# A change to a kernel

A Trainium2 kernel in Tile. Each change is traced through the code before it is run; then its result is given, and at the end why.

## The inputs

From the reference program:

~~~python
D_MODEL = 1024
BATCH = 1
SEQ = 512
DEPTH = 1
A_HEADS = 16
A_HEAD_DIM = 64
A_WIDTH = A_HEADS * A_HEAD_DIM
DILATED_PATTERNS = ((128, 1), (512, 4), (2048, 16))
N_BUCKETS = 32
MAX_EXACT = N_BUCKETS // 2
MAX_DISTANCE = 2048
M_HEADS = 4
M_WIDTH = 2 * D_MODEL
M_HEAD_DIM = M_WIDTH // M_HEADS
CONV_K = 4
QKV_BLOCK = 4
CHUNK = 64
EPS = 1e-6
N_IN = 4 * A_WIDTH + 3 * M_WIDTH + 2 * D_MODEL
SPLIT_POINTS = (A_WIDTH, 2 * A_WIDTH, 3 * A_WIDTH, 4 * A_WIDTH, 4 * A_WIDTH + M_WIDTH, 4 * A_WIDTH + 2 * M_WIDTH, 4 * A_WIDTH + 3 * M_WIDTH)
kernel_name = 'hybrid_dilated_attn_mlstm_gated'
_first_inputs = setup_inputs
_narrow_inputs = setup_inputs
~~~

The reference program's inputs, by name, type and shape:

~~~text
x: float32 [1, 512, 1024]
norm_in_g: float32 [1, 1024]
w_in: float32 [1, 1024, 12288]
gate_b: float32 [1, 2048]
conv_w: float32 [1, 4, 2048]
conv_b: float32 [1, 2048]
wq_m: float32 [1, 512, 4, 4]
wk_m: float32 [1, 512, 4, 4]
wv_m: float32 [1, 512, 4, 4]
w_if: float32 [1, 6144, 8]
b_if: float32 [1, 8]
head_norm_g: float32 [1, 2048]
skip_m: float32 [1, 2048]
w_pa: float32 [1, 1024, 1024]
w_pb: float32 [1, 2048, 1024]
w_out: float32 [1, 1024, 1024]
rel_bias: float32 [32, 16]
norm_out_g: float32 [1024]
~~~

## The kernel

This version passes the check below. Lines that stand in the diff are not repeated here, as marked.

~~~python
# ... lines 1 to 3 stand in the diff
import concourse.bass as bass
import concourse.tile as tile
from concourse import mybir
from concourse._compat import with_exitstack
F32 = mybir.dt.float32
F32R = mybir.dt.float32r
I32 = mybir.dt.int32
AF = mybir.ActivationFunctionType
OP = mybir.AluOpType
P = 128
T = 512
NT = T // P
D = 1024
NK = D // P
MW = 2048
NMT = MW // P
HEADS_A = 16
HEADS_M = 4
EPS = 1e-6
NEG = -1.0e30
# ... lines 24 to 54 stand in the diff
        PE.matmul(ps, ll, rh, start=False, stop=last)
    def rsqrt(v, n, name):
        y = small(name + "_y", n)
        t = small(name + "_t", n)
        V.tensor_scalar(y.bitcast(I32), v.bitcast(I32), -0.5, float(0x5F3759DF), op0=OP.mult, op1=OP.add)
        for _ in range(3):
            V.tensor_tensor(t, y, y, op=OP.mult)
            V.tensor_tensor(t, t, v, op=OP.mult)
            V.tensor_scalar(t, t, -0.5, 1.5, op0=OP.mult, op1=OP.add)
            V.tensor_tensor(y, y, t, op=OP.mult)
# ... lines 65 to 77 stand in the diff
        order += [a["win"][CZM + 4 * h + c] for c in range(4)]
        order += [a["wpb"][h, c] for c in range(4)]
    for p in range(HEADS_A // 2):
        if p % 2 == 0:
            order += [a["win"][CV + p], a["win"][CV + p + 1]]
        order += [a["win"][c + p] for c in (CQ, CK, CZA)]
    for d in range(NK):
        order += [a["win"][CG + d], a["win"][CG + NK + d]]
    order += [a["wpa"][d] for d in range(NK)]
# ... lines 87 to 96 stand in the diff
    def weights(ahead=NAHEAD):
        while len(ready) < min(len(order), used[0] + 1 + ahead):
            load_weights()
        used[0] += 1
# ... lines 101 to 107 stand in the diff
        V.tensor_scalar(ms, ss, 1.0 / D, EPS, op0=OP.mult, op1=OP.add)
        r = rsqrt(ms, 1, "rx")
        V.tensor_scalar(xin[t], xin[t], r, None, op0=OP.mult)
        xs.append(xin[t])
    xh, xl = [], []
    for k in range(NK):
        ps = sc_bank("xT")
        for t in range(NT):
            PE.transpose(ps[:, t * P:(t + 1) * P], xs[t][:, k * P:(k + 1) * P], ident)
        h = slot("xh", F32R)[:, :T]
        l = slot("xl", F32R)[:, :T]
        g = pc[:, PC_NG + k:PC_NG + k + 1]
        A.activation(h, ps, AF.Copy, scale=g)
        V.scalar_tensor_tensor(l, ps, g, h.bitcast(F32), op0=OP.mult, op1=OP.subtract)
        xh.append(h)
        xl.append(l)
    def proj_t(name):
        hi, lo = weights()
        ps = mm_bank(name)
        for k in range(NK):
            c = slice(k * P, (k + 1) * P)
            mm3(ps, hi[:, c], lo[:, c], xh[k], xl[k], k == 0, k == NK - 1)
        return ps
    def proj_n(name):
        hl = [weights(), weights(NAHEAD - 1)]
        for t in range(NT):
            ps = mm_bank(name)[:, :256]
            tt = slice(t * P, (t + 1) * P)
            for k in range(NK):
                hi, lo = hl[k // 4]
# ... lines 138 to 151 stand in the diff
        V.tensor_scalar(c, xm[:, 0:T], w(0), half[:, 64 + ct:65 + ct], op0=OP.mult, op1=OP.add)
        for j in range(1, 4):
            V.scalar_tensor_tensor(c, xm[:, j:j + T], w(j), c, op0=OP.mult, op1=OP.add)
        th = slot("cth")[:, :T]
        A.activation(th, c, AF.Tanh)
        V.scalar_tensor_tensor(c, th, 1.0, c, op0=OP.add, op1=OP.mult)
        return c
    def split(src, name, n=T):
        h = slot(name + "h", F32R)[:, :n]
        l = slot(name + "l", F32R)[:, :n]
        A.activation(h, src, AF.Copy)
        V.tensor_sub(l, src, h.bitcast(F32))
        return h, l
    ust = [[slot("ust", F32R)[:, :512].rearrange("p (c m) -> p c m", c=4) for _ in range(4)] for _ in range(2)]
    def fold_gates():
        for m in range(2):
            for q in range(4):
# ... lines 169 to 178 stand in the diff
            u = slot("usum")[:, :128].rearrange("p (c g) -> p c g", c=NMT)
            first = True
            for n in ns:
                for o in range(4):
                    if first:
                        V.tensor_copy(u, wrep[n][:, :, o, :])
                        first = False
                    else:
                        V.tensor_add(u, u, wrep[n][:, :, o, :])
            for q in range(4):
                for g in range(2):
                    src = u[:, 4 * q:4 * q + 4, 4 * g:4 * g + 4]
                    uh = ust[m][q][:, :, 32 * g:32 * g + 4]
                    V.tensor_copy(uh, src)
                    V.tensor_sub(ust[m][q][:, :, 64 + 32 * g:68 + 32 * g], src, uh.bitcast(F32))
    def block_mats(names, h):
# ... lines 195 to 201 stand in the diff
        bq, bk = block_mats(("bqt", "bkt"), h)
        ps = sc_bank("M")
        for c in range(4):
            cc = slice(c * P, (c + 1) * P)
            PE.matmul(ps[:, cc], bk[:, cc], bq[:, cc], start=True, stop=True)
        Mh, Ml = slot("Mh", F32R)[:, :512], slot("Ml", F32R)[:, :512]
        sc = 512.0 ** -0.5
# ... lines 209 to 216 stand in the diff
    for ct in range(NMT):
        h, c = divmod(ct, 4)
        ps = proj_t("xm")
        if c == 0:
            Mh, Ml = fold_qk(h)
            sps = [sc_bank("S") for _ in range(3)]
# ... lines 223 to 234 stand in the diff
        kh, kl = split(ps, "kp")
        mh, ml = split(m[:, 3:], "xm")
        if ct == 0:
            fold_gates()
        for i, (w, x) in enumerate(((1, mh), (1, ml), (0, ch), (0, cl))):
            PE.matmul(gps, ust[w][ct // 4][:, ct % 4, :], x, start=ct == 0 and i == 0,
                      stop=ct == NMT - 1 and i == 3)
        for j in range(NT):
            t0 = j * P
            q0 = min(t0, T - 256)
            b, o = ((0, 0), (1, 0), (2, 0), (2, 256))[j]
            ss = slice(t0, t0 + P)
            mm3(sps[b][:, o:o + T - q0], kh[:, ss], kl[:, ss], ch[:, q0:], cl[:, q0:], c == 0 and j < 3, c == 3 and j != 2)
        if c == 3:
            sr = wide("sraw")
            A.activation(sr[:, 0:512], sps[0], AF.Copy)
            A.activation(sr[:, 512:896], sps[1][:, :384], AF.Copy)
            A.activation(sr[:, 896:1152], sps[2][:, :256], AF.Copy)
            A.activation(sr[:, 1152:1280], sps[2][:, 384:], AF.Copy)
            sraw.append(sr)
    def row(name, dt=F32):
        return slot(name, dt)[:4, :T]
    s1, s2, li, f = row("s1"), row("s2"), row("li"), row("f")
    V.tensor_copy(s2, gps[96:100])
    V.tensor_add(f, gps[32:36], s2)
    V.tensor_scalar(f, f, bif[:, 1:2], None, op0=OP.add)
    V.tensor_copy(s1, gps[64:68])
    V.tensor_add(li, gps[0:4], s1)
    V.tensor_scalar(li, li, bif[:, 0:1], None, op0=OP.add)
    nab, ex, u1, lnu, d1, t1 = (row(n) for n in ("nab", "ex", "u1", "lnu", "d1", "t1"))
    V.scalar_tensor_tensor(nab, f, -1.0, f, op0=OP.mult, op1=OP.min)
    A.activation(ex, nab, AF.Exp)
    V.tensor_scalar(u1, ex, 1.0, None, op0=OP.add)
    A.activation(lnu, u1, AF.Ln)
    V.scalar_tensor_tensor(d1, u1, -1.0, ex, op0=OP.add, op1=OP.subtract)
    V.tensor_scalar(t1, ex, 0.5, -1.0, op0=OP.mult, op1=OP.add)
    V.tensor_mul(d1, d1, t1)
    V.tensor_add(lnu, lnu, d1)
    lf = row("lf")
    V.scalar_tensor_tensor(lf, f, 0.0, lnu, op0=OP.min, op1=OP.subtract)
    ones = row("ones")
    G.memset(ones, 1.0)
    bb, aa, AA, em = row("bb"), row("aa"), row("AA"), row("em")
    V.tensor_tensor_scan(bb, ones, lf, 0.0, op0=OP.mult, op1=OP.add)
    V.tensor_sub(aa, li, bb)
    V.tensor_tensor_scan(AA, aa, aa, 0.0, op0=OP.max, op1=OP.max)
    V.tensor_add(em, bb, AA)
    A.activation(em, em, AF.Exp, scale=-1.0)
    ps = sc_bank("aT")
    for t in range(NT):
# ... lines 285 to 298 stand in the diff
        th = [slot("tho")[:, :T] for _ in range(NT)]
        for c in range(2):
            for t, ps in proj_n("om"):
                A.activation(th[t][:, 256 * c:256 * c + 256], ps, AF.Tanh, scale=0.5)
        return th
    def silu2(ps, name):
        z = slot(name)[:, :T]
        A.activation(z, ps, AF.Tanh, scale=0.5)
        V.scalar_tensor_tensor(z, z, 1.0, ps, op0=OP.add, op1=OP.mult)
        return z
    def head(h):
        bv, = block_mats(("bv",), h)
        ps = sc_bank("Abc")
        PE.matmul(ps, sel[:, h, :], Ah, start=True, stop=False)
        PE.matmul(ps, sel[:, h, :], Al, start=False, stop=True)
        Abc = slot("Abc")[:, :T]
        A.activation(Abc, ps, AF.Copy)
        wh, wl = wide_t("Wh"), wide_t("Wl")
        sr = sraw[h]
        off = (0, 512, 896, 1152)
        for j in range(NT):
            t0 = j * P
            n = T - t0
            aj = aT[:, j, 0, h:h + 1]
            e = slot("E")[:, :n]
            V.scalar_tensor_tensor(e[:, :P], Abc[:, t0:t0 + P], aj, cmask, op0=OP.subtract, op1=OP.max)
            A.activation(e[:, :P], e[:, :P], AF.Exp, scale=-1.0)
            if n > P:
                A.activation(e[:, P:], Abc[:, t0 + P:], AF.Exp, scale=-1.0, bias=aj)
            oo = slice(off[j], off[j] + n)
            V.tensor_mul(e, sr[:, oo], e)
            A.activation(wh[:, oo], e, AF.Copy)
            V.tensor_sub(wl[:, oo], e, wh[:, oo].bitcast(F32))
# ... lines 332 to 338 stand in the diff
            ps = sc_bank("v")
            for c in range(4):
                cc = slice(c * P, (c + 1) * P)
                PE.matmul(ps[:, cc], xm[c][:, s * P:(s + 1) * P], bv[:, cc], start=True, stop=True)
            v1, v2 = slot("vh", F32R)[:, :514], slot("vl", F32R)[:, :514]
            G.memset(v1[:, 512:].bitcast(F32), 1.0)
            G.memset(v2[:, 512:].bitcast(F32), 0.0)
            A.activation(v1[:, :512], ps, AF.Copy)
            V.tensor_sub(v2[:, :512], ps, v1[:, :512].bitcast(F32))
            vh.append(v1)
            vl.append(v2)
        tho = gate_o(h)
        mv = small("mv", 8)
        rr = small("rr", 4)
        us = []
        for t in range(NT):
            pa = pv_bank("num")
            pb = pv_bank("num")
            for j in range(t + 1):
                tt = slice(off[j] + (t - j) * P, off[j] + (t - j + 1) * P)
                mm3(pa[:, :256], wh[:, tt], wl[:, tt], vh[j][:, :256], vl[j][:, :256], j == 0, j == t)
            for j in range(t + 1):
                tt = slice(off[j] + (t - j) * P, off[j] + (t - j + 1) * P)
                mm3(pb[:, :258], wh[:, tt], wl[:, tt], vh[j][:, 256:], vl[j][:, 256:], j == 0, j == t)
            u = tho[t]
            V.scalar_tensor_tensor(u[:, :256], tho[t][:, :256], 1.0, pa[:, :256], op0=OP.add, op1=OP.mult)
            V.scalar_tensor_tensor(u[:, 256:], tho[t][:, 256:], 1.0, pb[:, :256], op0=OP.add, op1=OP.mult)
            V.tensor_scalar(rr[:, t:t + 1], pb[:, 256:257], 2.0, None, op0=OP.mult)
            bs = small("bs", 6)
            V.bn_stats(bs, u)
            V.bn_aggr(mv[:, 2 * t:2 * t + 2], bs)
            us.append(u)
        V.scalar_tensor_tensor(rr, rr, -1.0, rr, op0=OP.mult, op1=OP.max)
        V.scalar_tensor_tensor(rr, aT[:, :, 1, h], 2.0, rr, op0=OP.mult, op1=OP.max)
        V.reciprocal(rr, rr)
        va = small("va", 4)
        V.tensor_mul(va, mv.rearrange("p (t w) -> p t w", w=2)[:, :, 1], rr)
        V.tensor_mul(va, va, rr)
        V.tensor_scalar(va, va, EPS, None, op0=OP.add)
        rs = rsqrt(va, 4, "rh")
        V.tensor_mul(rs, rs, rr)
        for t in range(NT):
            V.tensor_scalar(us[t], us[t], mv[:, 2 * t:2 * t + 1], rs[:, t:t + 1], op0=OP.subtract, op1=OP.mult)
        z = [silu2(proj_t("zm"), "zm") for c in range(4)]
# ... lines 383 to 389 stand in the diff
            ct = 4 * h + c
            ps = sc_bank("hT")
            for t in range(NT):
                PE.transpose(ps[:, t * P:(t + 1) * P], us[t][:, c * P:(c + 1) * P], ident)
            V.scalar_tensor_tensor(sx[c], ps, hs[:, ct:ct + 1], sx[c], op0=OP.mult, op1=OP.add)
            V.tensor_mul(z[c], sx[c], z[c])
            h_, l_ = split(z[c], "y")
            yh.append(h_)
            yl.append(l_)
        for dp in range(4):
            hi, lo = weights()
            for dd in range(2):
                d = 2 * dp + dd
                ps = mm_bank("ym")
                for c in range(4):
                    cc = slice(c * 256 + dd * P, c * 256 + (dd + 1) * P)
                    mm3(ps, hi[:, cc], lo[:, cc], yh[c], yl[c], c == 0, c == 3)
                if h == 0:
                    ym[d] = slot("ymacc")[:, :T]
                    A.activation(ym[d], ps, AF.Copy)
# ... lines 410 to 430 stand in the diff
        if h == 0:
            fr = rel_rows()
    yaf = []
    vv = None
    for p in range(HEADS_A // 2):
        if p % 2 == 0:
            vv = []
            for t, ps in proj_n("va"):
                v = slot("va", F32R)[:, :512].rearrange("p (h w c) -> p h w c", h=4, w=2)
                src = ps.rearrange("p (h c) -> p h c", h=4)
                A.activation(v[:, :, 0, :], src, AF.Copy, scale=0.5)
                V.scalar_tensor_tensor(v[:, :, 1, :], src, 0.5, v[:, :, 0, :].bitcast(F32),
                                       op0=OP.mult, op1=OP.subtract)
                vv.append(v)
        qps = proj_t("qa")
        qh = [slot("qh", F32R)[:, :T] for _ in range(2)]
        ql = [slot("ql", F32R)[:, :T] for _ in range(2)]
        for w in range(2):
            src = qps[64 * w:64 * w + 64]
            for o in (0, 64):
                A.activation(qh[w][o:o + 64], src, AF.Copy, scale=0.125)
            for o in (0, 64):
                V.scalar_tensor_tensor(ql[w][o:o + 64], src, 0.125, qh[w][64 * w:64 * w + 64].bitcast(F32),
                                       op0=OP.mult, op1=OP.subtract)
        kps = proj_t("ka")
        kk = [slot("kk", F32R)[:, :T] for _ in range(2)]
        for w in range(2):
            src = kps[64 * w:64 * w + 64]
            o, o2 = 64 * w, 64 - 64 * w
            A.activation(kk[w][o:o + 64], src, AF.Copy)
            V.tensor_sub(kk[w][o2:o2 + 64], src, kk[w][o:o + 64].bitcast(F32))
        z = silu2(proj_t("za"), "za")
        ya = slot("ya")[:, :T]
        tmp = slot("yt")[:, :T]
# ... lines 465 to 472 stand in the diff
                n = P * (i + 1)
                N = max(n, 256)
                ps = sc_bank("sa")
                qq = slice(i * P, (i + 1) * P)
                PE.matmul(ps[:, :N], qh[w][:, qq], kk[w][:, :N], start=True, stop=False)
                PE.matmul(ps[:, :N], ql[w][:, qq], kk[w][:, :N], start=False, stop=True)
                s = pt[:, P * (i * (i + 1) // 2):][:, :n]
                mx, sm = small("mx", 1), small("sm", 1)
                V.tensor_tensor_reduce(s, ps[:, :n], tb[:, 512 - n:], op0=OP.add, op1=OP.min, scale=-1.0,
                                       scalar=3.0e38, accum_out=mx)
                A.activation(s, s, AF.Exp, scale=-1.0, bias=mx, accum_out=sm)
                V.reciprocal(sm, sm)
                V.tensor_scalar(s, s, sm, None, op0=OP.mult)
                pr.append(s)
            po = pv_bank("pv")
            pth, ptl = wide_t("pTh"), wide_t("pTl")
            off = (0, 512, 896, 1152)
            for j in range(NT):
                t0 = j * P
                q0 = min(t0, T - 256)
                ps = sc_bank("pT")
                for i in range(j, NT):
                    PE.transpose(ps[:, i * P:(i + 1) * P], pr[i][:, t0:t0 + P], ident)
                th, tl = pth[:, off[j]:off[j] + T - q0], ptl[:, off[j]:off[j] + T - q0]
                if q0 < t0:
                    G.memset(th[:, :t0 - q0].bitcast(F32), 0.0)
                    G.memset(tl[:, :t0 - q0].bitcast(F32), 0.0)
                A.activation(th[:, t0 - q0:], ps[:, t0:], AF.Copy)
                V.tensor_sub(tl[:, t0 - q0:], ps[:, t0:], th[:, t0 - q0:].bitcast(F32))
                lv = vv[j][:, 2 * (p % 2) + w].rearrange("p w c -> p (w c)")
                PE.matmul(po[:, q0:], lv, th, start=j == 0, stop=False)
                PE.matmul(po[:, q0:], lv, tl, start=False, stop=j == NT - 1)
            o, o2 = 64 * w, 64 - 64 * w
            A.activation(tmp[o:o + 64], po[o2:o2 + 64], AF.Copy)
            V.tensor_add(ya[o:o + 64], po[o:o + 64], tmp[o:o + 64])
        V.tensor_mul(ya, ya, z)
        yaf.append(ya)
    ga = []
    for d in range(NK):
        for g in range(2):
            ps = proj_t("gate")
            th = slot("thg")[:, :T]
            A.activation(th, ps, AF.Tanh, scale=0.5, bias=hs[:, 32 + 8 * g + d:33 + 8 * g + d])
            if g == 0:
# ... lines 517 to 524 stand in the diff
        hi, lo = weights()
        ps = mm_bank("ya")
        for c in range(NK):
            cc = slice(c * P, (c + 1) * P)
            mm3(ps, hi[:, cc], lo[:, cc], yah[c], yal[c], c == 0, c == NK - 1)
        V.scalar_tensor_tensor(ga[d], ga[d], 1.0, ps, op0=OP.add, op1=OP.mult)
        V.tensor_add(ga[d], ga[d], ym[d])
        h_, l_ = split(ga[d], "mg")
# ... lines 533 to 540 stand in the diff
            wl_ = wide_t("woh"), wide_t("wol")
        else:
            wl_ = None
        pieces = []
        for c in range(2):
            cc = slice(512 * c, 512 * c + 512)
            if wl_ is None:
                pieces.append(split(raw[:, cc], "wo"))
            else:
                A.activation(wl_[0][:, cc], raw[:, cc], AF.Copy)
                V.tensor_sub(wl_[1][:, cc], raw[:, cc], wl_[0][:, cc].bitcast(F32))
                pieces.append((wl_[0][:, cc], wl_[1][:, cc]))
        woh.append([x[0] for x in pieces])
# ... lines 554 to 561 stand in the diff
            ps = mm_bank("out")
            for d in range(NK):
                mm3(ps, mh[d][:, tt], ml[d][:, tt], woh[d][c], wol[d][c], d == 0, d == NK - 1)
            V.scalar_tensor_tensor(xr[:, cc], ps, 0.5, xr[:, cc], op0=OP.mult, op1=OP.add)
            junk = slot("junk")[:, :T]
            A.activation(junk, xr[:, cc], AF.Square, accum_out=sq[:, c:c + 1])
        ms = small("mso", 1)
        V.tensor_add(ms, sq[:, 0:1], sq[:, 1:2])
        V.tensor_scalar(ms, ms, 1.0 / D, EPS, op0=OP.mult, op1=OP.add)
        r = rsqrt(ms, 1, "ro")
# ... lines 572 to 579 stand in the diff
NWIDE = 4
NWT = 4
def _bucket(dist):
    with np.errstate(divide="ignore"):
        d = np.maximum(dist, 16).astype(np.float32) / np.float32(16)
        large = 16 + (np.log(d) / np.float32(math.log(2048 / 16)) * np.float32(16)).astype(np.int32)
    return np.where(dist < 16, dist, np.minimum(large, 31))
def _constants():
    j = np.arange(640)
    dist = 511 - j
    ok = (dist >= 0) & (j < 639)
    count = (ok & (dist <= 128)).astype(np.int64) + (ok & (dist % 4 == 0)) + (ok & (dist % 16 == 0))
    lnmask = np.where(count > 0, np.log(np.maximum(count, 1)), NEG).astype(np.float32)
    b = _bucket(np.clip(dist, 0, 511))
    onehot = (np.arange(32)[:, None] == b[None, :]).astype(np.float32)
    s, t = np.arange(P)[:, None], np.arange(P)[None, :]
    return {
        "onehot": onehot,
        "lnmask": np.ascontiguousarray(np.broadcast_to(lnmask, (16, 640))),
        "ident": np.eye(P, dtype=np.float32),
        "cmask": np.where(t < s, BIG, 0.0).astype(np.float32),
        "sel": np.ascontiguousarray(np.broadcast_to(np.eye(4, dtype=np.float32)[:, :, None], (4, 4, P))),
    }
def _layouts(i):
    def cols(v, n):
        return v.reshape(n, P).T
    w = i["w_in"][0]
    tform = w.reshape(NK, P, 96, P).transpose(2, 1, 0, 3).reshape(96, P, 1024)
    nform = w.reshape(2, 4, P, 48, 256).transpose(3, 0, 2, 1, 4).reshape(96, P, 1024)
    win = tform.copy()
    for c0, c1 in ((CV, CZA), (COM, CG)):
        win[c0:c1] = nform[c0:c1]
    pc = np.concatenate([
        cols(i["norm_in_g"][0], NK),
        i["conv_w"][0].reshape(4, NMT, P).transpose(2, 1, 0).reshape(P, 64),
        cols(i["conv_b"][0], NMT), cols(i["head_norm_g"][0], NMT), cols(i["skip_m"][0], NMT),
        cols(i["gate_b"][0], NMT)], axis=1)
    def blockdiag(m, transposed):
        o = np.zeros((NMT, 32, 4, 32, 4), m.dtype)
        m = m.reshape(NMT, 32, 4, 4)
        for g in range(32):
            o[:, g, :, g, :] = m[:, g].transpose(0, 2, 1) if transposed else m[:, g]
        return o.reshape(HEADS_M, 4, P, P).transpose(0, 2, 1, 3).reshape(HEADS_M, P, 512)
    mats = (i["wq_m"][0], i["wk_m"][0], i["wv_m"][0])
    brow = np.stack([m.reshape(NMT, P, 4).transpose(1, 0, 2) for m in mats], axis=1)
    wrep = np.repeat(i["w_if"][0].reshape(3, NMT, 32, 1, 32), 4, axis=3).reshape(3, NMT, P, 4, 8)
    wrep = wrep.transpose(0, 2, 1, 3, 4)
    return {
        "x": i["x"][0],
        "win": win,
        "wpb": i["w_pb"][0].reshape(4, 4, P, 4, 256).transpose(0, 3, 2, 1, 4).reshape(4, 4, P, 1024),
        "wpa": i["w_pa"][0].reshape(NK, P, NK, P).transpose(2, 1, 0, 3).reshape(NK, P, 1024),
        "w_out": i["w_out"][0],
        "pc": pc,
        "bqt": blockdiag(mats[0], True),
        "bkt": blockdiag(mats[1], True),
        "bv": blockdiag(mats[2], False),
        "brow": brow,
        "wrep": wrep,
        "bif": i["b_if"][0].reshape(2, 4).T,
        "rel_bias": i["rel_bias"],
        "norm_out_g": i["norm_out_g"],
    }
def kernel(**inputs):
    import concourse.bacc as _bacc
    from concourse.bass_utils import run_bass_kernel_spmd as _run
    host = {k: np.asarray(v) for k, v in inputs.items()}
    feeds = {**_layouts(host), **_constants()}
    nc = _bacc.Bacc("TRN2", target_bir_lowering=False, num_devices=1)
    arrays, aps = {}, {}
    for name, v in feeds.items():
        v = np.ascontiguousarray(v)
        arrays[f"in_{name}_dram"] = v
        aps[name] = nc.dram_tensor(f"in_{name}_dram", v.shape, mybir.dt.from_np(v.dtype), kind="ExternalInput").ap()
    out = nc.dram_tensor("out_0_dram", (T, D), F32, kind="ExternalOutput").ap()
    with tile.TileContext(nc) as tc:
        hybrid_layer(tc, aps, out)
    r = _run(nc, [arrays], core_ids=[0])
    return r.results[0]["out_0_dram"].reshape(1, T, D)
~~~

## The check

Each version is built for the chip and then run in the instruction-level simulator with its race detector on. The run must end, and the outputs must be finite and agree with the reference within bounds. A version can fail by a data race, a semaphore race, a deadlock, NaN or inf, wrong values, a read of memory that it has not written, or a refusal by the build. The simulator fills memory that was never written with NaN and refuses most reads of bytes that still belong to an earlier tile. Tile gives a tile its slot at its first write; tiles of one tag take their slots in the order in which the code first writes them, while other ready work may be reordered; a deadlock over slots is found when the kernel is built.

## Change 1, to the kernel above

~~~diff
--- before.py
+++ after.py
@@ -1,3 +1,4 @@
+import heapq
 import math
 from contextlib import ExitStack
 import numpy as np
@@ -24,31 +25,256 @@
 BIG = 1.0e30
 CQ, CK, CV, CZA, CXM, CZM, COM, CG = 0, 8, 16, 24, 32, 48, 64, 80
 PC_NG, PC_CW, PC_CB, PC_HG, PC_SK, PC_GB, PC_N = 0, 8, 72, 88, 104, 120, 136
+class Buf:
+    def __init__(self, make, tag, row, psum=False):
+        self.make, self.tag, self.row, self.psum = make, tag, row, psum
+        self.real, self.left, self.log = None, 0, []
+    def get(self):
+        if self.real is None:
+            self.real = self.make()
+        return self.real
+class View:
+    def __init__(self, buf, shadow, chain=()):
+        self.buf, self.shadow, self.chain = buf, shadow, chain
+    def then(self, f):
+        return View(self.buf, f(self.shadow), self.chain + (f,))
+    def get(self):
+        x = self.buf.get()
+        for f in self.chain:
+            x = f(x)
+        return x
+    def __getitem__(self, key):
+        return self.then(lambda x: x[key])
+    def rearrange(self, *a, **k):
+        return self.then(lambda x: x.rearrange(*a, **k))
+    def to_broadcast(self, s):
+        return self.then(lambda x: x.to_broadcast(s))
+    def bitcast(self, d):
+        return self.then(lambda x: x.bitcast(d))
+    @property
+    def cols(self):
+        return math.prod(self.shadow.shape[1:])
+    def box(self):
+        ap = self.shadow.ap
+        if self.buf.psum:
+            return 0, 1, 0, 1
+        if self.buf.row is None:
+            o = self.shadow.offset
+            return 0, 1, o, o + 1 + sum(s * (n - 1) for s, n in ap)
+        p, f = divmod(self.shadow.offset, self.buf.row)
+        return p, p + ap[0][1], f, f + 1 + sum(s * (n - 1) for s, n in ap[1:])
+class Op:
+    def __init__(self, eng, fn, args, kw, prio):
+        self.eng, self.fn, self.args, self.kw, self.prio = eng, fn, args, kw, prio
+        self.need, self.users, self.allocs = set(), [], []
+        self.ready = 0.0
+class Recorder:
+    ENGINES = ("tensor", "vector", "scalar", "gpsimd", "sync")
+    def __init__(self, nc, base):
+        self.nc, self.base, self.ops = nc, base, []
+        self.caps, self.order = {}, {}
+        self.ahead = 0
+    def engine(self, name):
+        rec = self
+        class Proxy:
+            def __getattr__(self, fn):
+                return lambda *a, **k: rec.add(name, fn, a, k)
+        return Proxy()
+    def buf(self, make, shape, dt, tag=None, cap=1, psum=False, dram=False):
+        steps, s = [], 1
+        for n in reversed(shape):
+            steps.insert(0, [s, n])
+            s *= n
+        shadow = bass.AP(tensor=self.base, offset=0, ap=steps)
+        if dt != F32:
+            shadow = shadow.bitcast(dt)
+        if tag is not None:
+            self.caps[tag] = cap
+        return View(Buf(make, tag, None if dram else s // shape[0], psum), shadow)
+    def add(self, eng, fn, args, kw):
+        op = Op(eng, fn, args, kw, len(self.ops) - self.ahead)
+        ins = [x for x in (*args[1:], *(v for k, v in kw.items() if k != "accum_out")) if isinstance(x, View)]
+        outs = [x for x in (args[0], kw.get("accum_out")) if isinstance(x, View)]
+        for v in ins:
+            self.depend(op, v, False)
+        for v in outs:
+            self.depend(op, v, True)
+        op.bufs = {v.buf for v in (*ins, *outs)}
+        for b in op.bufs:
+            b.left += 1
+        op.cost, op.after = self.cost(op, ins, outs)
+        self.ops.append(op)
+    def depend(self, op, v, write):
+        b, (p0, p1, f0, f1) = v.buf, v.box()
+        if not b.log and b.tag is not None:
+            assert write
+            op.allocs.append(b)
+            self.order.setdefault(b.tag, []).append(b)
+        keep = []
+        for e in b.log:
+            o, w, q0, q1, g0, g1 = e
+            if o is not op and (w or write) and p0 < q1 and q0 < p1 and f0 < g1 and g0 < f1:
+                op.need.add(o)
+                if write and p0 <= q0 and q1 <= p1 and f0 <= g0 and g1 <= f1:
+                    continue
+            keep.append(e)
+        keep.append((op, write, p0, p1, f0, f1))
+        b.log = keep
+    @staticmethod
+    def cost(op, ins, outs):
+        if not outs:
+            return 60, 100
+        out, n = outs[0], outs[0].cols
+        src = ins[0] if ins else out
+        if op.fn == "dma_start":
+            return 60, 0
+        if op.eng == "tensor":
+            if op.fn == "transpose":
+                return 4 * 64 / 2.4 if n > 8 else 27, 250
+            rate = 1 if src.shadow.dtype == F32R else 4
+            if rate == 1 and n < 256:
+                return 213, 250
+            return max(rate * n / 2.4, 213 if rate == 4 else 0), 250
+        if op.eng == "scalar":
+            extra = sum(93 for k in ("scale", "bias") if isinstance(op.kw.get(k), View))
+            extra += 93 if "accum_out" in op.kw else 0
+            return 0.833 * n + (50 if src.buf.psum else 93) + extra, 140
+        if op.eng == "gpsimd":
+            return 2.0 * n + 40 if op.fn != "memset" else 0.9 * n + 30, 140
+        fast = op.fn in ("tensor_scalar", "tensor_copy", "memset") and not src.buf.psum
+        per = 0.52 if fast else 1.04
+        if op.fn in ("bn_stats",):
+            n = src.cols
+        if op.fn == "reciprocal":
+            per = 6.25
+        if op.fn == "tensor_tensor_scan":
+            per = 2.08
+        return per * n + 68, 140
+    def issue(self, reserve):
+        todo = {}
+        for op in self.ops:
+            op.users, op.ready = [], 0.0
+            todo[op] = len(op.need)
+        for op in self.ops:
+            for o in op.need:
+                o.users.append(op)
+        free = dict(self.caps)
+        left = {b: b.left for op in self.ops for b in op.bufs}
+        pending = {t: list(bs) for t, bs in self.order.items()}
+        ready = {e: [] for e in self.ENGINES}
+        idle = {e: 0.0 for e in self.ENGINES}
+        link, hw = 0.0, 0.0
+        events, seq, done = [], 0, []
+        def at(t, kind, what):
+            nonlocal seq
+            seq += 1
+            heapq.heappush(events, (t, seq, kind, what))
+        def room(op):
+            for b in op.allocs:
+                earlier = pending[b.tag].index(b)
+                if free[b.tag] < 1 + min(earlier, reserve.get(b.tag, 1 << 30)):
+                    return False
+            return True
+        for op in self.ops:
+            if not todo[op]:
+                at(0.0, "ready", op)
+        while events:
+            now = events[0][0]
+            while events and events[0][0] <= now:
+                _, _, kind, what = heapq.heappop(events)
+                if kind == "ready":
+                    heapq.heappush(ready[what.eng], (what.prio, id(what), what))
+                elif kind == "free":
+                    free[what.tag] += 1
+            for e in self.ENGINES:
+                if idle[e] > now or not ready[e]:
+                    continue
+                blocked, op = [], None
+                while ready[e]:
+                    x = heapq.heappop(ready[e])
+                    if room(x[2]):
+                        op = x[2]
+                        break
+                    blocked.append(x)
+                    if len(blocked) > 40:
+                        break
+                for x in blocked:
+                    heapq.heappush(ready[e], x)
+                if op is None:
+                    continue
+                for b in op.allocs:
+                    free[b.tag] -= 1
+                    pending[b.tag].remove(b)
+                done.append(op)
+                op.start = now
+                end = now + op.cost
+                idle[e] = end
+                at(end, "idle", e)
+                seen = end + op.after
+                if e == "sync":
+                    shape = next(x.shadow.shape for x in op.args if isinstance(x, View))
+                    hw = max(hw, now) + 450
+                    begin = max(link, hw + 650)
+                    link = begin + max(math.prod(shape) * 4 / 359, 64)
+                    seen = link + 900
+                for u in op.users:
+                    lag = 0 if e == u.eng == "tensor" else op.after
+                    u.ready = max(u.ready, seen if e == "sync" else end + lag)
+                    todo[u] -= 1
+                    if not todo[u]:
+                        at(max(u.ready, now), "ready", u)
+                for b in op.bufs:
+                    left[b] -= 1
+                    if not left[b] and b.tag is not None:
+                        at(seen, "free", b)
+        if len(done) < len(self.ops):
+            return None
+        return max(idle.values()), done
+    def run(self, reserves):
+        best = None
+        for r in reserves:
+            got = self.issue(r)
+            if got is not None and (best is None or got[0] < best[0]):
+                best = got
+        for n,op in enumerate(best[1]):
+            for b in op.allocs:
+                if b.tag=='w1408': print(n,op.start,op.fn,op.prio,b.tag)
+            a = [x.get() if isinstance(x, View) else x for x in op.args]
+            k = {n: x.get() if isinstance(x, View) else x for n, x in op.kw.items()}
+            getattr(getattr(self.nc, op.eng), op.fn)(*a, **k)
+        return best[0]
 @with_exitstack
 def hybrid_layer(ctx, tc, a, out):
     nc = tc.nc
-    V, A, PE, G = nc.vector, nc.scalar, nc.tensor, nc.gpsimd
+    R = Recorder(nc, a["win"].tensor)
+    V, A, PE, G, SP = (R.engine(e) for e in ("vector", "scalar", "tensor", "gpsimd", "sync"))
     cpool = ctx.enter_context(tc.tile_pool(name="const", bufs=1))
     upool = ctx.enter_context(tc.tile_pool(name="slots", bufs=1))
     wpool = ctx.enter_context(tc.tile_pool(name="weights", bufs=1))
     spool = ctx.enter_context(tc.tile_pool(name="small", bufs=1))
     dpool = ctx.enter_context(tc.tile_pool(name="dram", bufs=1, space=bass.MemoryType.DRAM))
     psum = ctx.enter_context(tc.tile_pool(name="psum", bufs=1, space=bass.MemoryType.PSUM))
-    def slot(name, dt=F32, p=P, n=516):
-        return upool.tile([p, n], dt, name=name, tag="u", bufs=NSLOT)
-    def bank(tag, name, bufs):
-        return psum.tile([P, 512], F32, name=name, tag=tag, bufs=bufs)
+    def tile_of(pool, shape, dt, name, tag, cap, psum=False):
+        return R.buf(lambda: pool.tile(shape, dt, name=name, tag=tag, bufs=cap), shape, dt, tag, cap, psum)
+    def slot(name, dt=F32):
+        return tile_of(upool, [P, 516], dt, name, "u", NSLOT)
     def mm_bank(name):
-        return bank("mm", name, 2)
+        return tile_of(psum, [P, 512], F32, name, "mm", 2, True)
     def sc_bank(name):
-        return bank("x", name, 6)
+        return tile_of(psum, [P, 512], F32, name, "x", 6, True)
     pv_bank = sc_bank
-    def wide(name, dt=F32, n=1280):
-        return upool.tile([P, n], dt, name=name, tag="w1280", bufs=NWIDE)
-    def wide_t(name, n=1408):
-        return upool.tile([P, n], F32R, name=name, tag="w1408", bufs=NWT)
+    def wide(name, dt=F32):
+        return tile_of(upool, [P, 1280], dt, name, "w1280", NWIDE)
+    def wide_t(name):
+        return tile_of(upool, [P, 1408], F32R, name, "w1408", NWT)
     def small(name, n):
-        return spool.tile([P, n], F32, name=name, tag=name, bufs=3)
+        return tile_of(spool, [P, 8], F32, name, "small", NSMALL)[:, :n]
+    def const(name, shape, dt=F32):
+        return R.buf(lambda: cpool.tile(shape, dt, name=name), shape, dt)
+    def raw_chunk(name, p=P):
+        return tile_of(wpool, [P, 1024], F32, name, "raw", NRAW)[:p]
+    def dram(name, shape):
+        return R.buf(lambda: dpool.tile(shape, F32, name=name), shape, F32, dram=True)
     def mm3(ps, lh, ll, rh, rl, first, last):
         PE.matmul(ps, lh, rh, start=first, stop=False)
         PE.matmul(ps, lh, rl, start=False, stop=False)
@@ -65,13 +291,13 @@
         return y
     xin = []
     for t in range(NT):
-        xt = wpool.tile([P, D], F32, name="xin", tag="raw", bufs=NRAW)
-        nc.sync.dma_start(xt, a["x"][t * P:(t + 1) * P, :])
+        xt = raw_chunk("xin")
+        SP.dma_start(xt, a["x"][t * P:(t + 1) * P, :])
         xin.append(xt)
-    ident = cpool.tile([P, P], F32, name="ident")
-    nc.scalar.dma_start(ident, a["ident"])
-    pc = cpool.tile([P, PC_N], F32, name="pc")
-    nc.scalar.dma_start(pc, a["pc"])
+    ident = const("ident", [P, P], F32)
+    SP.dma_start(ident, a["ident"])
+    pc = const("pc", [P, PC_N], F32)
+    SP.dma_start(pc, a["pc"])
     order = [a["win"][CXM + c] for c in range(NMT)]
     for h in range(HEADS_M):
         order += [a["win"][COM + 4 * h + c] for c in range(4)]
@@ -87,10 +313,10 @@
     ready = []
     used = [0]
     def load_weights():
-        raw = wpool.tile([P, 1024], F32, name="raw", tag="raw", bufs=NRAW)
-        nc.sync.dma_start(raw, order[len(ready)])
-        hi = wpool.tile([P, 1024], F32R, name="whi", tag="whi", bufs=NHL)
-        lo = wpool.tile([P, 1024], F32R, name="wlo", tag="wlo", bufs=NHL)
+        raw = raw_chunk("raw")
+        SP.dma_start(raw, order[len(ready)])
+        hi = tile_of(wpool, [P, 1024], F32R, "whi", "whi", NHL)
+        lo = tile_of(wpool, [P, 1024], F32R, "wlo", "wlo", NHL)
         A.activation(hi, raw, AF.Copy)
         V.tensor_sub(lo, raw, hi.bitcast(F32))
         ready.append((hi, lo))
@@ -101,7 +327,7 @@
         return ready[used[0] - 1]
     xs = []
     for t in range(NT):
-        sq = wpool.tile([P, 1024], F32, name="sq", tag="whi", bufs=NHL)
+        sq = tile_of(wpool, [P, 1024], F32, "sq", "whi", NHL)
         ss = small("ss", 1)
         A.activation(sq, xin[t], AF.Square, accum_out=ss)
         ms = small("ms", 1)
@@ -138,14 +364,14 @@
                 c = slice((k % 4) * 256, (k % 4 + 1) * 256)
                 mm3(ps, xh[k][:, tt], xl[k][:, tt], hi[:, c], lo[:, c], k == 0, k == NK - 1)
             yield t, ps
-    half = cpool.tile([P, 96], F32, name="half")
+    half = const("half", [P, 96], F32)
     V.tensor_scalar(half[:, 0:80], pc[:, PC_CW:PC_CW + 80], 0.5, None, op0=OP.mult)
-    hs = cpool.tile([P, 48], F32, name="hs")
+    hs = const("hs", [P, 48], F32)
     V.tensor_scalar(hs, pc[:, PC_HG:PC_HG + 48], 0.5, None, op0=OP.mult)
-    cmask = cpool.tile([P, P], F32, name="cmask")
-    nc.scalar.dma_start(cmask, a["cmask"])
-    bif = cpool.tile([4, 2], F32, name="bif")
-    nc.scalar.dma_start(bif, a["bif"])
+    cmask = const("cmask", [P, P], F32)
+    SP.dma_start(cmask, a["cmask"])
+    bif = const("bif", [4, 2], F32)
+    SP.dma_start(bif, a["bif"])
     def conv_silu(xm, ct):
         c = slot("conv")[:, :T]
         w = lambda j: half[:, ct * 4 + j:ct * 4 + j + 1]
@@ -169,10 +395,10 @@
                 G.memset(ust[m][q].bitcast(F32), 0.0)
         wrep = []
         brow = slot("brow")[:, :192].rearrange("p (n c o) -> p n c o", n=3, o=4)
-        nc.scalar.dma_start(brow, a["brow"])
+        SP.dma_start(brow, a["brow"])
         for n in range(3):
             w = slot("wrep")[:, :512].rearrange("p (c o g) -> p c o g", c=NMT, o=4)
-            nc.scalar.dma_start(w, a["wrep"][n])
+            SP.dma_start(w, a["wrep"][n])
             V.tensor_mul(w, w, brow[:, n, :, :, None].to_broadcast([P, NMT, 4, 8]))
             wrep.append(w)
         for m, ns in ((0, (0, 1)), (1, (2,))):
@@ -195,7 +421,7 @@
         out_ = []
         for n in names:
             b = slot(n)[:, :512]
-            nc.sync.dma_start(b, a[n][h])
+            SP.dma_start(b, a[n][h])
             out_.append(b)
         return out_
     def fold_qk(h):
@@ -209,8 +435,8 @@
         A.activation(Mh, ps, AF.Copy, scale=sc)
         V.scalar_tensor_tensor(Ml, ps, sc, Mh.bitcast(F32), op0=OP.mult, op1=OP.subtract)
         return Mh, Ml
-    xmd = dpool.tile([NMT, P, T], F32, name="xmd")
-    sxd = dpool.tile([NMT, P, T], F32, name="sxd")
+    xmd = dram("xmd", [NMT, P, T])
+    sxd = dram("sxd", [NMT, P, T])
     gps = pv_bank("gates")
     sps = None
     sraw = []
@@ -223,12 +449,12 @@
         m = slot("xm")[:, :T + 3]
         G.memset(m[:, 0:3], 0.0)
         A.activation(m[:, 3:], ps, AF.Copy)
-        nc.scalar.dma_start(xmd[ct], m[:, 3:])
+        SP.dma_start(xmd[ct], m[:, 3:])
         xc = conv_silu(m, ct)
         ch, cl = split(xc, "xc")
         s = slot("sx")[:, :T]
         V.tensor_scalar(s, xc, hs[:, 16 + ct:17 + ct], None, op0=OP.mult)
-        nc.scalar.dma_start(sxd[ct], s)
+        SP.dma_start(sxd[ct], s)
         ps = sc_bank("kp")
         cc = slice(c * P, (c + 1) * P)
         mm3(ps, Mh[:, cc], Ml[:, cc], ch, cl, True, True)
@@ -285,14 +511,14 @@
         tt = slice(t * P, (t + 1) * P)
         PE.transpose(ps[:, 8 * t:8 * t + 4], aa[:, tt], ident[:4, :4])
         PE.transpose(ps[:, 8 * t + 4:8 * t + 8], em[:, tt], ident[:4, :4])
-    aT = cpool.tile([P, NT, 2, 4], F32, name="aT")
+    aT = const("aT", [P, NT, 2, 4], F32)
     V.tensor_copy(aT.rearrange("p t w h -> p (t w h)"), ps[:, :32])
     Ah, Al = row("Ah", F32R), row("Al", F32R)
     A.activation(Ah, AA, AF.Copy)
     V.tensor_sub(Al, AA, Ah.bitcast(F32))
-    selr = cpool.tile([4, 4, P], F32, name="selr")
-    nc.scalar.dma_start(selr, a["sel"])
-    sel = cpool.tile([4, 4, P], F32R, name="sel")
+    selr = const("selr", [4, 4, P], F32)
+    SP.dma_start(selr, a["sel"])
+    sel = const("sel", [4, 4, P], F32R)
     V.tensor_copy(sel, selr)
     ym = [None] * NK
     def gate_o(h):
@@ -332,7 +558,7 @@
         xm = []
         for c in range(4):
             x_ = slot("xmr")[:, :T]
-            nc.sync.dma_start(x_, xmd[4 * h + c])
+            SP.dma_start(x_, xmd[4 * h + c])
             xm.append(x_)
         vh, vl = [], []
         for s in range(NT):
@@ -383,7 +609,7 @@
         sx = []
         for c in range(4):
             x_ = slot("sxr")[:, :T]
-            nc.sync.dma_start(x_, sxd[4 * h + c])
+            SP.dma_start(x_, sxd[4 * h + c])
             sx.append(x_)
         yh, yl = [], []
         for c in range(4):
@@ -410,21 +636,21 @@
                 else:
                     V.tensor_add(ym[d], ym[d], ps)
     def rel_rows():
-        onehot = wpool.tile([32, 640], F32, name="onehot", tag="raw", bufs=NRAW)
-        nc.scalar.dma_start(onehot, a["onehot"])
-        relb = cpool.tile([32, HEADS_A], F32, name="relb")
-        nc.scalar.dma_start(relb, a["rel_bias"])
-        lnm = wpool.tile([16, 640], F32, name="lnm", tag="raw", bufs=NRAW)
-        nc.scalar.dma_start(lnm, a["lnmask"])
-        frow = wpool.tile([16, 640], F32, name="frow", tag="raw", bufs=NRAW)
+        onehot = raw_chunk("onehot", 32)[:, :640]
+        SP.dma_start(onehot, a["onehot"])
+        relb = const("relb", [32, HEADS_A], F32)
+        SP.dma_start(relb, a["rel_bias"])
+        lnm = raw_chunk("lnm", 16)[:, :640]
+        SP.dma_start(lnm, a["lnmask"])
+        frow = raw_chunk("frow", 16)[:, :640]
         for c0 in (0, 320):
             ps = sc_bank("frow")[:16, :320]
             PE.matmul(ps, relb, onehot[:, c0:c0 + 320], start=True, stop=True)
             V.tensor_add(frow[:, c0:c0 + 320], ps, lnm[:, c0:c0 + 320])
-        fd = dpool.tile([16, 640], F32, name="fd")
-        nc.scalar.dma_start(fd, frow)
-        fr = dpool.tile([16, P, 640], F32, name="fr")
-        nc.scalar.dma_start(fr, fd[:, None, :].to_broadcast([16, P, 640]))
+        fd = dram("fd", [16, 640])
+        SP.dma_start(fd, frow)
+        fr = dram("fr", [16, P, 640])
+        SP.dma_start(fr, fd[:, None, :].to_broadcast([16, P, 640]))
         return fr
     for h in range(HEADS_M):
         head(h)
@@ -465,8 +691,8 @@
         for w in range(2):
             hd = 2 * p + w
             tb = slot("tb")[:, :512]
-            nc.sync.dma_start(tb, bass.AP(tensor=fr.tensor, offset=fr.offset + hd * P * 640 + 127,
-                                          ap=[[639, P], [1, 512]]))
+            SP.dma_start(tb, fr[hd].then(lambda r: bass.AP(tensor=r.tensor, offset=r.offset + 127,
+                                                           ap=[[639, P], [1, 512]])))
             pt = wide("p")
             pr = []
             for i in range(NT):
@@ -517,8 +743,8 @@
                 ga.append(th)
             else:
                 V.scalar_tensor_tensor(ym[d], th, 1.0, ym[d], op0=OP.add, op1=OP.mult)
-    go = cpool.tile([P, D], F32, name="go")
-    nc.sync.dma_start(go, a["norm_out_g"][None, :].to_broadcast([P, D]))
+    go = const("go", [P, D], F32)
+    SP.dma_start(go, a["norm_out_g"][None, :].to_broadcast([P, D]))
     mh, ml, woh, wol = [], [], [], []
     yah, yal = zip(*[split(y, "ya") for y in yaf])
     for d in range(NK):
@@ -533,8 +759,8 @@
         mh.append(h_)
         ml.append(l_)
     for d in range(NK):
-        raw = wpool.tile([P, 1024], F32, name="raw", tag="raw", bufs=NRAW)
-        nc.sync.dma_start(raw, a["w_out"][d * P:(d + 1) * P, :])
+        raw = raw_chunk("raw")
+        SP.dma_start(raw, a["w_out"][d * P:(d + 1) * P, :])
         if d < 2:
             wl_ = wide("woh", F32R), wide("wol", F32R)
         elif d < 4:
@@ -554,8 +780,8 @@
         wol.append([x[1] for x in pieces])
     for t in range(NT):
         tt = slice(t * P, (t + 1) * P)
-        xr = wpool.tile([P, D], F32, name="xr", tag="raw", bufs=NRAW)
-        nc.sync.dma_start(xr, a["x"][tt, :])
+        xr = raw_chunk("xr")
+        SP.dma_start(xr, a["x"][tt, :])
         sq = small("sq2", 2)
         for c in range(2):
             cc = slice(512 * c, 512 * c + 512)
@@ -572,8 +798,11 @@
         for c in range(2):
             cc = slice(512 * c, 512 * c + 512)
             V.scalar_tensor_tensor(xr[:, cc], xr[:, cc], r, go[:, cc], op0=OP.mult, op1=OP.mult)
-            nc.sync.dma_start(out[tt, cc], xr[:, cc])
-NSLOT = 52
+            SP.dma_start(out[tt, cc], xr[:, cc])
+    with tc.manual_schedule():
+        print("predicted", R.run([{"u": k, "mm": 0, "x": 2, "small": 8} for k in (0, 4, 8, 16, 64)]))
+NSMALL = 40
+NSLOT = 51
 NRAW = 4
 NHL = 4
 NAHEAD = 2
~~~

### Trace

1. Hunks in order.
 - Imports: `heapq` is added.
 - New classes: `Buf`, `View`, `Op` and `Recorder` arrive, and `V, A, PE, G, SP` become proxies. Calls are stored, a modelled schedule picks an order, and `run` emits it.
 - Allocators: `slot`, `mm_bank`, `sc_bank`, `wide`, `wide_t` and `small` now give lazy views. All small tiles move to one tag `small` of `[P, 8]`, `NSMALL = 40`.
 - Loads: every scalar-queue DMA moves to `SP`. `onehot`, `lnm` and `frow` become slices of a `[P, 1024]` raw chunk.
 - DRAM: `xmd`, `sxd`, `fd` and `fr` are views, and `tb` uses `fr[hd].then(...)`.
 - Tail: `with tc.manual_schedule(): ... R.run(...)`. `NSLOT` goes from 52 to 51.

2. Does the space still fit? The sum in bytes per partition, with a slot of 2064 padded to 2080:
 - u: 51*2080 = 106080
 - w1280: 4*5120 = 20480
 - w1408: 4*5632 = 22528
 - raw, whi, wlo: 3*4*4096 = 49152
 - small: 40*32 = 1280
 - constants: ident 512, pc 544, half 384, hs 192, cmask 512, bif 32, aT 128, selr 2048, sel 2048, relb 64, go 4096 = 10560

 The total is 210080, against about 208 KiB. PSUM has mm 2 plus x 6, which is eight banks. Both fit.

3. Does the recorder see every operand? `ins` takes `args[1:]` and all keywords but `accum_out`, so `bias=mx`, `scale=g` and positional scalars such as `rs[:, t:t + 1]` are included. `outs` takes `args[0]` and `accum_out`. Every printed call has its destination first. For `A.activation(s, s, AF.Exp, scale=-1.0, bias=mx, accum_out=sm)`, s, mx and sm are all recorded, s twice. The entry for the op itself is kept because `o is not op` fails. Nothing is missed.

4. Can dropping log entries lose an order? An entry is dropped only after `op.need.add(o)` and only when the new write covers its box. A later access overlapping the old box overlaps the new one, hence depends on the new op and transitively on the old. Strided views such as `v[:, :, 0, :]` give a box larger than the bytes, which only adds edges. For PSUM, `box` returns `0, 1, 0, 1`, so all matmuls into one bank stay in recorded order. In the third S bank, j=2 (c==0, start) precedes j=3 with start False, as recorded. The gates bank over 64 matmuls also keeps start first. The accumulate bits behave as the PSUM page states for the first matmul of a bank.

5. Boxes in SBUF: a `slot` has row 516, and `xm[:, j:j + T]` for j=3 gives offset 3, box f 3..515, which overlaps the copy at 3..515; for j=1 the box overlaps the memset at 0..3 too. For `qh[w][o:o + 64]` with o=64 the offset is 64*516, so divmod gives p=64. Slices of `small` keep row 8. Bitcasts among F32, F32R and I32 keep the element size, so offsets stay valid.

6. DRAM: `xmd[ct]` has offset ct*65536 and extent 65536, so read 4h+c waits only for its own write. `tb`: r.offset + 127 with last element 639*127 + 511 = 81664; plus 127 is 81791, below 81920. For hd=15 the view stays inside `fr`. The real chain applies the same lambda to the real tile slice, giving `fr.offset + hd*P*640 + 127` as before. The edges `fd` write, `fr` write, `tb` read are all logged.

7. First access: `assert write` demands that a tagged buffer be written first. `xm` starts with `G.memset(m[:, 0:3])`, `v1` with its memset, `pt` with the reduce, and `frow` with two halves of 320 before the DMA reads `[:16, :640]`. onehot is written in `[:32, :640]`, and the matmul reads `c0:c0 + 320` only. No unwritten byte is read there. The `half` columns 80 to 95 are never read by the printed lines.

8. Does the emitted order deadlock over slots? In `issue`, a slot is counted free only after `left[b]` reaches zero, meaning every user of the old tile has already been put into `done`. Each new tile therefore finds an old one whose accessors all come earlier in the emitted order. `allocs` are decremented at issue, and `x.get()` creates the tile at exactly that op. Dependencies, slot waits and in-order engine queues all point backward in one list, so no cycle can form, even with all DMAs on one queue.

9. Can `issue` fail for all five reserves, so that `best[1]` raises? With `"u": 64`, an out-of-order allocation needs `free >= 1 + earlier`, so all earlier tiles still fit. raw, whi, wlo, w1280 and w1408 have no entry and get the same rule. u peak in code order:
 - a head holds xh/xl 16, ym 8, xm 4, vh/vl 8, tho 4, Ah and Al, and Abc, bv and E, 45 in all;
 - attention holds 16 + 8 + 8 + 4 + 6 + 3 plus two tb, 47;
 - the ya phase is about 40.

 These are under 51, as far as the printed lines show.

10. The x tag has reserve 2, which is weaker. In the S phase gates 1 and S 3 are held, leaving 2 for kp and M. A later M bank needs `free >= 3` when two or more earlier ones are pending, and its bqt/bkt slots need u room past every tile of the four blocks between. Under `"u": 64` that holds it back, so starvation of S is not reached by a printed path. A `None` for a greedy reserve is skipped by `got is not None`.

11. Search cut-off: `len(blocked) > 40` stops a scan, but the heap is ordered by `prio`, the code order, so the earliest needed load is seen first. For raw loads ready at time zero the earliest raw has earlier=0 and passes once one is free.

12. Emission: `for n,op in enumerate(best[1])` with `{n: ... for n, x in op.kw.items()}` has its own comprehension scope. `op.start` is printed from the last trial only, which is harmless. The `w1408` print is debugging output, and no operand depends on it.

13. Queues: the Sync queue carries plain copies, all fp32 to fp32, so no cast rule applies. The `fr` broadcast is 2048 runs over 16 engines, 128 each, far under 65,535. Ordering between the DMAs `fd` to `fr` to `tb` rests on completion waits that the tile framework places, not on queue order.

14. Values: accumulation chains (`ym`, `u`, conv) are serialized by write edges, so the arithmetic is as before. Engine assignments are unchanged except for DMA.

15. Weighing: no fault was followed to an end. The riskiest new access is the reordered slot reuse across tags, closed by `left[b]` with `free[what.tag] += 1`. The next is the `tb` read of `fr`, closed by its box. What remains is how `manual_schedule` releases slots, on which the Trainium skill does not say; a misfit there would most likely show as a deadlock at build. The forecast is a pass.

Verdict before the run: it passes the check (chance of passing: 73 in 100).

### Result

The version deadlocked.

~~~text
DeadlockException: Deadlock detected!
Tile pTh_939 (needed by I-940, InstMemset from kernel.py::244) is waiting for a slot of tag 'w1408' of pool 'slots' (bufs=4); all of that tag's slots are held by pTh_925, pTh_931, pTl_928, pTl_936.
If the tiles on a line above must be live at the same time, raise bufs= for their tag or give some of them another tag.
  line 884, in kernel: with tile.TileContext(nc) as tc:
~~~

## Trying a fix

The message names `pTh_939`, wanted by the memset I-940, while `pTh_925`, `pTh_931`, `pTl_928` and `pTl_936` hold all four `w1408` slots. `depend` gives `op.allocs` to the first access in code order, for `pTh` the j=0 `A.activation`. At j=3 (t0=384, q0=256) `G.memset` writes `th[:, :128]`, columns 1152 to 1280, which no earlier access touches. Its `need` stays empty, so `issue` has it ready at 0.0 without a `room` test, and `x.get()` creates the tile there, uncounted. Memsets of later pairs take all four slots. Step 8 assumed that creation always falls on the allocating op. A repair must order every access to a tagged buffer after that op. Columns of `mv`, `rr`, `sr` and `tho` have the same gap; `depend` covers all.

~~~diff
--- before.py
+++ after.py
@@ -111,4 +111,7 @@
             op.allocs.append(b)
             self.order.setdefault(b.tag, []).append(b)
+            b.first = op
+        elif b.tag is not None and b.first is not op:
+            op.need.add(b.first)
         keep = []
         for e in b.log:
~~~

Every later access to a tagged buffer now waits in the model for the op that passed `room`, so `x.get()` creates the tile where `free` was reduced, and a fifth `w1408` tile waits for the last use of an earlier one. The new edges point backward in recorded order, so they close no cycle, and space is unchanged. A changed greedy order could make all five reserves return `None`, or expose a later fault; the nearly in-order `"u": 64` makes the first less likely. Chance of passing: 79 in 100.

The patched version passed the check.

The run confirms that ordering all later accesses behind the reserving op cures the fault for the check; the patched version was not run on a chip. `mv`, `rr`, `sr` and `tho` were not tested alone. The j=3 memsets lose their head start over j=0. "Memsets of later pairs take all four slots" is false: the first two pairs hold them. "without a `room` test" is loose: `room` returns True on empty `allocs`. "A repair must order every access" is too strict: charging the slot at whichever access is issued first would also count it where the tile is created.

## Why change 1 failed

The deciding rule is printed with the check: Tile gives a tile its slot at its first write. Here that is the first write emitted, while `issue` counts the slot at the first access recorded, so the two must be one op. Before the change no recorder stood between: the calls reached Tile in code order, and Tile kept its own slot count.

On a chip. The build stops while the instructions are being ordered, so no program exists and nothing reaches a chip.

The trace in hindsight. Step 8 is the false step: "`allocs` are decremented at issue, and `x.get()` creates the tile at exactly that op." Following the pT loop to j=3 and asking what the memset needs and allocates would have shown it.

Step 7 looked only at the recorded first access: `assert write` checks recording order, not emission order. Step 9's claim that an out-of-order allocation needs `free >= 1 + earlier` fails where the tile is created by an op with empty `allocs`. Step 4 justified dropped edges but never asked about accesses that overlap nothing. Step 15 closed on the same accounting and assigned the remaining risk to `manual_schedule`, while the recorder's own slot count was already broken. The space sum in step 2 and the `tb` bounds in step 6 recount correctly.

To carry over. When a kernel gains its own reordering scheduler with lazily created tiles, check that the op charged for the slot precedes every other access to that tile, including writes to disjoint columns. Input-free ops such as memsets deserve a first look: where no earlier access overlaps their bytes, they are ready at time zero.
